# A change to a kernel

A Trainium2 kernel in Tile. Each change is traced through the code before it is run; then its result is given, and at the end why.

## The inputs

From the reference program:

~~~python
D_MODEL = 1024
BATCH = 1
SEQ = 512
DEPTH = 1
DA_HEADS = 8
DA_DK = 64
DA_DV = 2 * DA_DK
Q_BLOCK = 128
ML_HEADS = 4
ML_DK = 128
ML_DV = 256
ML_CHUNK = 128
CONV_K = 4
PEER_HEADS = 8
PEER_TOPK = 16
N_KEYS = 128
N_EXPERTS = N_KEYS * N_KEYS
PEER_DKEY = 128
PEER_CHUNK = 128
DA_QK_W = DA_HEADS * 2 * DA_DK
DA_V_W = DA_HEADS * DA_DV
ML_QK_W = ML_HEADS * ML_DK
ML_V_W = ML_HEADS * ML_DV
IN_SIZES = (DA_QK_W, DA_QK_W, DA_V_W, ML_QK_W, ML_QK_W, ML_V_W, ML_V_W,
            ML_HEADS, ML_HEADS, D_MODEL, D_MODEL)
IN_W = sum(IN_SIZES)
ALPHA = (2 * DEPTH) ** 0.25
BETA = (8 * DEPTH) ** -0.25
LN_EPS = 1e-5
kernel_name = "hybrid_diffattn_mlstm_peer_deepnorm_adaln"
_drawn_inputs = setup_inputs
def setup_inputs(seed: int = 0) -> dict:
    key = jax.random.key(seed)
    ks = jax.random.split(key, 26)
    f32 = jnp.float32
    nrm = lambda k, shape, s: jax.random.normal(k, shape, f32) * s
    gain = lambda k, shape: 1.0 + 0.02 * jax.random.normal(k, shape, f32)
    b_if = jnp.stack([0.1 * jax.random.normal(ks[4], (DEPTH, ML_HEADS), f32),
                      jnp.linspace(3.0, 6.0, ML_HEADS, dtype=f32)[None, :]
                      + 0.1 * jax.random.normal(ks[5], (DEPTH, ML_HEADS), f32)], axis=1)
    return {
        "x": nrm(ks[0], (BATCH, SEQ, D_MODEL), 1.0),
        "c": nrm(ks[1], (BATCH, D_MODEL), 1.0),
        "w_ada": nrm(ks[2], (DEPTH, D_MODEL, 6 * D_MODEL), 0.5 * D_MODEL ** -0.5),
        "b_ada": nrm(ks[3], (DEPTH, 6 * D_MODEL), 0.02),
        "w_in": nrm(ks[6], (DEPTH, D_MODEL, IN_W), D_MODEL ** -0.5),
        "b_if": b_if,
        "conv_w": nrm(ks[7], (DEPTH, CONV_K, 2 * ML_QK_W), CONV_K ** -0.5),
        "conv_b": nrm(ks[8], (DEPTH, 2 * ML_QK_W), 0.02),
        "da_lambda": nrm(ks[9], (DEPTH, 4, DA_DK), 0.1),
        "da_subln_g": gain(ks[10], (DEPTH, DA_DV)),
        "ml_norm_g": gain(ks[11], (DEPTH, ML_V_W)),
        "w_br_attn": nrm(ks[12], (DEPTH, DA_V_W, D_MODEL), BETA * DA_V_W ** -0.5),
        "w_br_mlstm": nrm(ks[13], (DEPTH, ML_V_W, D_MODEL), BETA * ML_V_W ** -0.5),
        "w_out": nrm(ks[14], (DEPTH, D_MODEL, D_MODEL), BETA * D_MODEL ** -0.5),
        "ln1_g": gain(ks[15], (DEPTH, D_MODEL)),
        "ln1_b": nrm(ks[16], (DEPTH, D_MODEL), 0.02),
        "peer_wq": nrm(ks[17], (DEPTH, D_MODEL, PEER_HEADS * PEER_DKEY), D_MODEL ** -0.5),
        "peer_keys": nrm(ks[18], (DEPTH, 2, N_KEYS, PEER_DKEY // 2), (PEER_DKEY // 2) ** -0.5),
        "peer_u": nrm(ks[19], (DEPTH, N_EXPERTS, D_MODEL), D_MODEL ** -0.5),
        "peer_v": nrm(ks[20], (DEPTH, N_EXPERTS, D_MODEL), BETA * PEER_HEADS ** -0.5),
        "ln2_g": gain(ks[21], (DEPTH, D_MODEL)),
        "ln2_b": nrm(ks[22], (DEPTH, D_MODEL), 0.02),
    }
def setup_inputs(seed=0):
    import zlib
    import numpy as np
    out = dict(_drawn_inputs(seed))
    spreads = {}
    factors = {'b_ada': 8.0,
     'b_if': 3.12,
     'conv_w': 5.294,
     'conv_b': 64.0,
     'da_lambda': 8.0,
     'da_subln_g': 61.728,
     'ml_norm_g': 64.0,
     'ln1_g': 7.963,
     'ln1_b': 7.982,
     'ln2_g': 7.468,
     'ln2_b': 7.748,
     'peer_wq': 4.786,
     'peer_keys': 4.757,
     'peer_u': 5.278,
     'peer_v': 4.678}
    for name, (base, spread) in spreads.items():
        noise = np.random.default_rng([zlib.crc32(name.encode()), seed]).standard_normal(out[name].shape)
        drawn = base * np.exp(spread * noise) if base else spread * noise
        out[name] = __import__('jax').numpy.asarray(drawn.astype(out[name].dtype))
    for name, factor in factors.items():
        out[name] = (out[name] * factor).astype(out[name].dtype)
    return out
~~~

## The kernel

This version passes the check below. Parts that the changes do not touch are left out, as marked.

~~~python
import numpy as np
import concourse.bacc as _bacc
import concourse.bass as bass
import concourse.tile as _tile
from concourse import mybir
from concourse.bass_utils import run_bass_kernel_spmd as _run
F32 = mybir.dt.float32
F16 = mybir.dt.float16
BF16 = mybir.dt.bfloat16
U32 = mybir.dt.uint32
AF = mybir.ActivationFunctionType
ALU = mybir.AluOpType
AX = mybir.AxisListType
PSUM = bass.MemoryType.PSUM
DRAM = bass.MemoryType.DRAM
D = 1024
T = 512
NT = 4
NJ = 8
HA = 8
HM = 4
ALPHA = 2.0 ** 0.25
EPS = 1e-5
NEG = -1.0e30
S_ACT = 16.0
S_W = 256.0
S_U = 64.0
S_V = 16.0
S_G = 4096.0
S_AT = 32768.0
S_Y = 4.0
S_WT = 4.0
Z = 1.0 / (S_ACT * S_W)
N1 = 72
OGN = [3, 3, 7, 7]
FILL_A = 2000
FILL_B = 2560
FILL_E = 6000
FILL_M = 1280
FILL_G = 640
FILL_S = 5000
FILL_R = 1600
FILL_H = 7000
DBG = {}
class Ordered:
    def __init__(self, tc):
        self.tc, self.prev = tc, None
    def _link(self, r):
        i = r.ins
        if self.prev is not None:
            self.tc.add_manual_dep(
                i, self.prev.name,
                mybir.DependencyInfo(mybir.DependencyClass.NoSync, mybir.DependencyReason.DATA),
                reason="order")
        self.prev = i
    def matmul(self, *a, **k):
        self._link(self.tc.nc.tensor.matmul(*a, **k))
    def transpose(self, *a, **k):
        self._link(self.tc.nc.tensor.transpose(*a, **k))
def body(tc, x, c, w_ada, b_ada, wz, wif, b_if, conv_w, conv_b, lam, subg, mlg,
         wba, wbm, wout, ln1g, ln1b, wq, keys, u, v, ln2g, ln2b, out):
    nc = tc.nc
    V, A, G = nc.vector, nc.scalar, nc.gpsimd
    pool = tc.tile_pool
    P = Ordered(tc)
    def dump(name, ap):
        if name in DBG:
            nc.sync.dma_start(DBG[name], ap)
    with pool(name="cst", bufs=1) as cst, pool(name="wts", bufs=1) as wts, \
# ... lines 70 to 72 left out
        def big(shape, dt, name):
            return bg.tile(shape, dt, name=name, tag="big", bufs=4)
        def t4(name, shape=(128, 1024), dt=F32):
            return wk.tile(list(shape), dt, name=name, tag="t4", bufs=4)
        def t2(name, shape=(128, T), dt=F32):
            return wk.tile(list(shape), dt, name=name, tag="t2", bufs=6)
        def small(name, n, bufs=4, dt=F32):
            return wk.tile([128, n], dt, name=name, tag=name, bufs=bufs)
        def ps_mm():
            return psp.tile([128, 512], F32, name="mm", tag="mm", bufs=2)
        def ps_s():
            return psp.tile([128, 512], F32, name="s", tag="s", bufs=3)
        def ps_tr():
            return psp.tile([128, 4, 128], F32, name="tr", tag="tr", bufs=2)
        def ps_o():
            return psp.tile([128, 512], F32, name="o", tag="o", bufs=1)
        jp = cst.tile([128, 128], F32, name="jp")
        G.iota(jp, pattern=[[1, 128]], base=0, channel_multiplier=-1,
               allow_small_or_imprecise_dtypes=True)
        ident = cst.tile([128, 128], F32, name="ident")
        V.tensor_scalar(ident, jp, 0.0, None, op0=ALU.is_equal)
        identb = cst.tile([128, 128], BF16, name="identb")
        V.tensor_scalar(identb, jp, 0.0, None, op0=ALU.is_equal)
        tri = cst.tile([128, 128], F32, name="tri")
        V.tensor_scalar(tri, jp, 0.0, None, op0=ALU.is_ge)
        negm = cst.tile([128, 128], BF16, name="negm")
        V.tensor_scalar(negm, jp, 0.0, NEG, op0=ALU.is_gt, op1=ALU.mult)
        ones = cst.tile([128, 128], F32, name="ones")
        V.memset(ones, 1.0)
        mhalf = cst.tile([128, 16], F32, name="mhalf")
        V.memset(mhalf, -0.5)
        def rsqrt(o, i):
            G.tensor_tensor(o, i, mhalf[:, :i.shape[1]], op=ALU.pow)
        def split(hi, lo, src, scale):
            A.activation(hi, src, AF.Copy, scale=scale)
            V.scalar_tensor_tensor(lo, src, scale, hi, op0=ALU.mult, op1=ALU.subtract)
        def load_w(piece, scale):
            raw = wts.tile([128, 1024], F32, name="raw", tag="raw", bufs=3)
            nc.sync.dma_start(raw, piece)
            hi = wts.tile([128, 1024], F16, name="whi", tag="whi", bufs=8)
            lo = wts.tile([128, 1024], F16, name="wlo", tag="wlo", bufs=8)
            split(hi, lo, raw, scale)
            return hi, lo
        def mm3_one(ps, op, first, last):
            ah, al, bh, bl = op
            P.matmul(ps, ah, bh, start=first, stop=False)
            P.matmul(ps, ah, bl, start=False, stop=False)
            P.matmul(ps, al, bh, start=False, stop=last)
        def mm3(ps, ops):
            n = len(ops)
            for i, op in enumerate(ops):
                mm3_one(ps, op, i == 0, i == n - 1)
        def mm3_gen(ps, ops):
            n = len(ops)
            for i, op in enumerate(ops):
                mm3_one(ps, op, i == 0, i == n - 1)
                yield 3 * op[2].shape[-1] / 2.4
        class Filler:
            def __init__(self):
                self.q = []
                self.done = set()
            def add(self, key, gen):
                self.q.append((key, gen))
            def step(self):
                while self.q:
                    key, g = self.q[0]
                    r = next(g, None)
                    if r is not None:
                        return r
                    self.done.add(key)
                    self.q.pop(0)
                return None
            def run(self, ns):
                while ns > 0:
                    r = self.step()
                    if r is None:
                        return
                    ns -= r
            def need(self, key):
                while key not in self.done:
                    if self.step() is None:
                        assert key in self.done, key
            def drain(self):
                while self.step() is not None:
                    pass
        F = Filler()
        def ln_stats(xt):
            st = wk.tile([128, 2, 6], F32, name="bst", tag="bst", bufs=2)
            for k in range(2):
                V.bn_stats(st[:, k], xt[:, k * 512:(k + 1) * 512])
            mv = small("mv", 2)
            V.bn_aggr(mv, st)
            ve = small("ve", 1)
            V.tensor_scalar(ve, mv[:, 1:2], EPS, None, op0=ALU.add)
            rs = small("rs", 1)
            rsqrt(rs, ve)
            return mv[:, 0:1], rs
        def normed(o, xt):
            mu, rs = ln_stats(xt)
            V.tensor_scalar(o, xt, mu, rs, op0=ALU.subtract, op1=ALU.mult)
        def normed_act(o, xt):
            mu, rs = ln_stats(xt)
            nb = small("nb", 1)
            V.scalar_tensor_tensor(nb, mu, -1.0, rs, op0=ALU.mult, op1=ALU.mult)
            A.activation(o, xt, AF.Identity, scale=rs, bias=nb)
        def zops(w, a, lo=0, hi=T):
            return [(w[0][:, j * 128:(j + 1) * 128], w[1][:, j * 128:(j + 1) * 128],
                     a[:, 0, j, lo:hi], a[:, 1, j, lo:hi]) for j in range(NJ)]
        def tok_op(a, w, j, t):
            ts = slice(t * 128, (t + 1) * 128)
            cs = slice((j % 2) * 512, (j % 2 + 1) * 512)
            return (a[:, 0, j, ts], a[:, 1, j, ts], w[j // 2][0][:, cs], w[j // 2][1][:, cs])
        cb = t4("cb")
        nc.sync.dma_start(cb, c.to_broadcast([128, 1024]))
        nx = big([128, NT, 1024], F32, "nx")
        for t in range(NT):
            nc.sync.dma_start(nx[:, t], x[t * 128:(t + 1) * 128])
        badac = cst.tile([128, 48], F32, name="badac")
        nc.sync.dma_start(badac, b_ada)
        def mod_cols(k, name, plus):
            return (cst.tile([128, 8], F32, name="mr" + name),
                    cst.tile([128, 8], F32, name="mc" + name), k, plus)
        def mod_col(m, j, w=None):
            raw_, o, k, plus = m
            if w is None:
                w = wts.tile([128, 1024], F32, name="wad", tag="raw", bufs=3)
            nc.sync.dma_start(w, w_ada[8 * k + j])
            V.scalar_tensor_tensor(w, w, 0.5, silc, op0=ALU.mult, op1=ALU.mult,
                                   accum_out=raw_[:, j:j + 1])
            V.scalar_tensor_tensor(o[:, j:j + 1], raw_[:, j:j + 1], plus,
                                   badac[:, 8 * k + j:8 * k + j + 1], op0=ALU.add, op1=ALU.add)
# ... lines 204 to 209 left out
        def mod_apply(hT, j, ps, sc, sh, lo=0, hi=T):
            f = t2("hf")
            n = hi - lo
            A.activation(f[:, :n], ps, AF.Identity, scale=sc[1][:, j:j + 1], bias=sh[1][:, j:j + 1])
            split(hT[:, 0, j, lo:hi], hT[:, 1, j, lo:hi], f[:, :n], S_ACT)
        def gate_row(m, r):
            for hf in range(2):
                ps = ps_tr()
                for j in range(4):
                    P.transpose(ps[:, j], m[1][:, 4 * hf + j:4 * hf + j + 1].to_broadcast([128, 128]),
                                ident)
                A.activation(r[:, hf * 512:(hf + 1) * 512], ps.rearrange("p a b -> p (a b)"), AF.Copy)
        with pool(name="fr", bufs=1) as fr:
            silc = fr.tile([128, 1024], F32, name="silc")
# ... lines 224 to 228 left out
            vA = keep.tile([128, 2, NT, 1024], F16, name="vA", tag="kA")
            def ev_v(t, b, ps):
                s = slice(b * 512, (b + 1) * 512)
                split(vA[:, 0, t, s], vA[:, 1, t, s], ps, Z * S_ACT)
# ... lines 233 to 235 left out
            def first_j(j):
                for (b, t), ps in zip(first, fps):
                    mm3_one(ps, tok_op(h1T, wv[b], j, t), j == 0, j == NJ - 1)
# ... lines 239 to 259 left out
            ld = cst.tile([128, 8], F32, name="ld")
# ... lines 261 to 268 left out
            ikl = cst.tile([128, 1], F32, name="ikl")
            V.tensor_scalar(ikl, ld[:, 5:6], 1.0, 512.0, op0=ALU.add, op1=ALU.mult)
            alf = cst.tile([128, 2], F32, name="alf")
            V.reciprocal(alf[:, 0:1], ikl)
            V.tensor_mul(alf[:, 1:2], ld[:, 4:5], alf[:, 0:1])
            sg = cst.tile([128, 1], F32, name="sg")
# ... lines 275 to 278 left out
            wifs = cst.tile([128, 2, 8, 8], F16, name="wifs")
            split(wifs[:, 0], wifs[:, 1], wifr.rearrange("p (a b) -> p a b", a=8), S_W)
            bifr = cst.tile([128, 8], F32, name="bifr")
            nc.sync.dma_start(bifr, b_if.to_broadcast([128, 8]))
            cw = cst.tile([128, 8, 4], F32, name="cw")
            nc.sync.dma_start(cw, conv_w)
            V.tensor_scalar(cw, cw, Z, None, op0=ALU.mult)
            cbi = cst.tile([128, 8], F32, name="cbi")
            nc.sync.dma_start(cbi, conv_b)
            mg = cst.tile([128, 8], F32, name="mg")
            nc.sync.dma_start(mg, mlg)
            V.tensor_scalar(mg, mg, 0.5 * S_Y, None, op0=ALU.mult)
            def tok_group(w, t, b, evict):
                ps = ps_mm()
                yield from mm3_gen(ps, [tok_op(h1T, w, j, t) for j in range(NJ)])
                evict(t, b, ps)
            def tok_block(p0, b, evict):
                w = [load_w(wz[p0 + 4 * b + k], S_W) for k in range(4)]
                for t in range(NT):
                    yield from tok_group(w, t, b, evict)
            def col_group(piece, evict):
                ps = ps_mm()
                yield from mm3_gen(ps, zops(load_w(piece, S_W), h1T))
                evict(ps)
            yaT = big([128, 2, HA, T], F16, "yaT")
            Q, K = {}, {}
            def ev_qk(dst, h, nm):
                def f(ps):
                    t_ = fr.tile([128, 2, T], F16, name=nm, tag="qk", bufs=10)
                    split(t_[:, 0], t_[:, 1], ps, Z * S_ACT)
                    dst[h] = t_
                return f
            SCO = 1.0 / (S_AT * S_ACT)
            st_ = {}
            def at_s(h, i):
# ... lines 314 to 316 left out
                if i == 0:
                    st_[h, "sums"] = wk.tile([128, 2, 4], F32, name="sums", tag="sums", bufs=3)
# ... lines 319 to 343 left out
            def at_t(h, i):
                a_ = st_[h, i]
                tp = ps_tr()
                for kt in range(i + 1):
                    P.transpose(tp[:, kt], a_[:, kt * 128:(kt + 1) * 128], ident)
                aT = fr.tile([128, 2, 4, 128], F16, name="aT", tag="aT", bufs=2)
                split(aT[:, 0, :i + 1], aT[:, 1, :i + 1], tp[:, :i + 1], S_AT)
                st_[h, i] = aT
# ... lines 352 to 380 left out
            def at_y(h):
                ob = st_[h, "ob"]
                tp = ps_tr()
                for i in range(NT):
                    P.transpose(tp[:, i], ob[:, i], ident)
                tpf = tp.rearrange("p a b -> p (a b)")
                A.activation(yaT[:, 0, h], tpf, AF.Identity, scale=sg, bias=0.0)
                V.scalar_tensor_tensor(yaT[:, 1, h], tpf, sg, yaT[:, 0, h],
                                       op0=ALU.mult, op1=ALU.subtract)
            vM = keep.tile([128, 2, NT, HM, 258], F16, name="vM", tag="kB")
            V.memset(vM[:, 0, :, :, 256:257], S_ACT)
            V.memset(vM[:, 1, :, :, 256:257], 0.0)
            gt = cst.tile([128, 12, 4, 4], F32, name="gt")
            zif = cst.tile([128, 4, 8], F32, name="zif")
            ac = cst.tile([128, 4, 4, 4], F32, name="ac")
            nMT = fr.tile([4, 512], F32, name="nMT")
# ... lines 397 to 422 left out
            def gates_b():
                ps = ps_mm()
                P.matmul(ps[:, 0:16], tri, lff, start=True, stop=True)
                P.matmul(ps[:, 16:32], ones, lff, start=True, stop=True)
                V.tensor_copy(b_.rearrange("p a b -> p (a b)"), ps[:, 0:16])
                V.tensor_copy(bL.rearrange("p a b -> p (a b)"), ps[:, 16:32])
                V.tensor_sub(al, zif[:, :, 0:4], b_)
                for cp in range(4):
                    V.tensor_copy(ac[:, cp, cp], al[:, cp])
                    for cc in range(cp + 1, 4):
                        V.tensor_add(ac[:, cp, cc], ac[:, cp, cc - 1], bL[:, cc - 1])
                yield 100
            def gates_c():
# ... lines 436 to 441 left out
                MT = t2("MT", (4, 4, 128))
                mp = small("mp", 4, 1)
                for cc in range(4):
                    V.tensor_tensor_scan(MT[:, cc], abT[0][:, cc], abT[0][:, cc],
                                         0.0 if cc == 0 else mp[0:4, cc - 1:cc],
                                         op0=ALU.max, op1=ALU.max)
                    V.tensor_add(mp[0:4, cc:cc + 1], MT[:, cc, 127:128], abT[1][:, cc, 127:128])
                V.tensor_scalar(nMT, MT.rearrange("p a b -> p (a b)"), -1.0, None, op0=ALU.mult)
                yield 500
            def gates_d():
                ps = ps_tr()
                for cc in range(4):
                    P.transpose(ps[:, cc, 0:4], nMT[:, cc * 128:(cc + 1) * 128], ident[0:4, 0:4])
                V.tensor_sub(fl, ps[:, :, 0:4], b_)
                V.tensor_scalar(fl, fl, 88.0, None, op0=ALU.min)
                A.activation(fl, fl, AF.Exp)
                yield 200
            def ev_vm(t, b, ps):
                pv = ps.rearrange("p (a b) -> p a b", a=2)
                split(vM[:, 0, t, 2 * b:2 * b + 2, 0:256], vM[:, 1, t, 2 * b:2 * b + 2, 0:256], pv,
                      Z * S_ACT)
            OG = []
            def ev_o(t, b, ps):
                if not OG:
                    OG.append(big([128, NT, 1024], F32, "og"))
                s = slice(b * 512, (b + 1) * 512)
                A.activation(OG[0][:, t, s], ps, AF.Tanh, scale=0.5 * Z)
                V.tensor_scalar(OG[0][:, t, s], OG[0][:, t, s], 1.0, None, op0=ALU.add)
            MQ, MK, MQK = {}, {}, []
            def ev_conv(dst, h, ch, nm):
                def f(ps):
                    a_ = t2("cva")
                    V.tensor_scalar(a_, ps, cw[:, ch, 3:4], cbi[:, ch:ch + 1], op0=ALU.mult, op1=ALU.add)
                    for d in (1, 2, 3):
                        V.scalar_tensor_tensor(a_[:, d:], ps[:, :T - d], cw[:, ch, 3 - d:4 - d],
                                               a_[:, d:], op0=ALU.mult, op1=ALU.add)
                    th = t2("cvt")
                    A.activation(th, a_, AF.Tanh, scale=0.5)
                    V.scalar_tensor_tensor(a_, th, 1.0, a_, op0=ALU.add, op1=ALU.mult)
                    if not MQK:
                        MQK.append(big([128, 8, 2, T], F16, "mqk"))
                    t_ = MQK[0][:, ch]
                    split(t_[:, 0], t_[:, 1], a_, 0.5 * S_ACT)
                    dst[h] = t_
                return f
            PTs, NUM, YT, YB = {}, {}, {}, {}
            def ml_m(h):
                nM = ps_tr().rearrange("p a b -> p (a b)")
                P.matmul(nM, ident[0:4, h:h + 1].to_broadcast([4, 128]), nMT, start=True, stop=True)
                Es = []
                for cp in range(4):
                    n = 128 * (4 - cp)
                    E = t2("E")
                    for cc in range(cp, 4):
                        V.tensor_scalar(E[:, (cc - cp) * 128:(cc - cp + 1) * 128],
                                        nM[:, cc * 128:(cc + 1) * 128], ac[:, cp, cc, h:h + 1], 0.0,
                                        op0=ALU.add, op1=ALU.min)
                    A.activation(E[:, :n], E[:, :n], AF.Exp)
                    V.tensor_mul(E[:, :128], E[:, :128], tri)
                    Es.append(E)
                PTs[h] = Es
            def ml_s(h, cp):
                q, k = MQ[h], MK[h]
                E = PTs[h][cp]
                n = 128 * (4 - cp)
                sm = ps_s()
                cs = slice(cp * 128, (cp + 1) * 128)
                mm3(sm[:, :n], [(k[:, 0, cs], k[:, 1, cs], q[:, 0, cp * 128:], q[:, 1, cp * 128:])])
                V.scalar_tensor_tensor(E[:, :n], sm[:, :n], 128.0 ** -0.5 / (S_ACT * S_ACT * 16.0),
                                       E[:, :n], op0=ALU.mult, op1=ALU.mult)
                pt = fr.tile([128, 2, T], F16, name="PT", tag="qk", bufs=10)
                split(pt[:, 0, :n], pt[:, 1, :n], E[:, :n], 1.0)
                PTs[h][cp] = pt
            def ml_v(h, cc):
                PT = PTs[h]
                num = ps_s()
                mm3(num[:, :257], [(PT[cp][:, 0, (cc - cp) * 128:(cc - cp + 1) * 128],
                                    PT[cp][:, 1, (cc - cp) * 128:(cc - cp + 1) * 128],
                                    vM[:, 0, cp, h, :257], vM[:, 1, cp, h, :257])
                                   for cp in range(cc + 1)])
                if cc == 0:
                    YB[h] = (t4("ymb", (128, 4, 256)), wk.tile([128, 6, 4], F32, name="q4", tag="q4",
                                                              bufs=2))
                yb, q4 = YB[h]
                A.activation(yb[:, cc], num[:, :256], AF.Copy)
                A.activation(q4[:, 1, cc:cc + 1], num[:, 256:257], AF.Abs)
                sq = small("sqm", 256, 1, BF16)
                A.activation(sq, yb[:, cc], AF.Square, accum_out=q4[:, 0, cc:cc + 1])
# ... lines 530 to 543 left out
            def ml_y(h):
                if not ymTl:
                    ymTl.append(keep.tile([128, 2, 8, T], F16, name="ymT", tag="kA"))
# ... lines 547 to 558 left out
            def merge_gate(j, br):
                def f(ps):
                    g_ = t4("gg", (128, T))
                    A.activation(g_, ps, AF.Tanh, scale=0.5 * Z)
                    gsave[j, br] = g_
                return col_group(wz[48 + 2 * j + br], f)
            def merge_br(j, br):
                w_, src = ((wba, yaT), (wbm, ymTl[0] if ymTl else None))[br]
                ps = ps_s()
                yield from mm3_gen(ps, zops(load_w(w_[j], S_W), src))
                g_ = gsave[j, br]
                V.scalar_tensor_tensor(g_, g_, 1.0, ps, op0=ALU.add, op1=ALU.mult)
                if br == 1:
                    if not yTl:
                        yTl.append(big([128, 2, NJ, T], F16, "yT"))
                    acc = gsave[j, 0]
                    V.tensor_add(acc, acc, g_)
                    split(yTl[0][:, 0, j], yTl[0][:, 1, j], acc, 0.5 / S_W)
            def rest_of_v():
                for t in (2, 3):
                    yield from tok_group(wv[1], t, 1, ev_v)
            cur = {"n": 0, "w": None}
            def next_tok(p0, evict):
                n = cur["n"] % 8
                cur["n"] += 1
                b, t = divmod(n, 4)
                if t == 0:
                    cur["w"] = [load_w(wz[p0 + 4 * b + k], S_W) for k in range(4)]
                yield from tok_group(cur["w"], t, b, evict)
            F.add("v", rest_of_v())
            extra = [("vm", next_tok(24, ev_vm)) for _ in range(8)]
            for m in range(HM):
                extra.append((("mq", m), col_group(wz[40 + 2 * m], ev_conv(MQ, m, m, "mq"))))
                extra.append((("mk", m), col_group(wz[41 + 2 * m], ev_conv(MK, m, 4 + m, "mk"))))
            gates = {0: gates_a, 1: gates_b, 2: gates_c, 3: gates_d}
            for h in range(HA):
                F.add(("q", h), col_group(wz[8 + 2 * h], ev_qk(Q, h, "q")))
                F.add(("k", h), col_group(wz[9 + 2 * h], ev_qk(K, h, "k")))
                if h in gates:
                    F.add("g", gates[h]())
                if h > 0:
                    for e in extra[2 * h - 2:2 * h]:
                        F.add(*e)
            for e in extra[14:]:
                F.add(*e)
            for g in range(8):
                F.add(("og", g), next_tok(32, ev_o))
            F.add("m", merge_gate(0, 0))
            F.add("m", merge_br(0, 0))
            F.add("m", merge_gate(0, 1))
            F.need(("k", 0))
            F.run(FILL_A)
            steps = [(h, i) for h in range(HA) for i in range(NT)]
            for n in range(len(steps) + 6):
                if n < len(steps):
                    h, i = steps[n]
                    F.need(("k", h))
                    at_s(h, i)
                F.run(FILL_B)
                if 0 <= n - 2 < len(steps):
                    at_t(*steps[n - 2])
                F.run(FILL_B)
# ... lines 621 to 645 left out
            dump("ymT", ymTl[0])
            for j in range(NJ):
                if j > 0:
                    F.add("m", merge_gate(j, 0))
# ... lines 650 to 652 left out
                for m in (gt1, sc2, sh2, gt2):
                    mod_col(m, j)
                F.drain()
            yT = yTl[0]
            dump("yT", yT)
            rows = big([128, 3, 1024], F32, "rows")
            g1r, lg, lb = rows[:, 0], rows[:, 1], rows[:, 2]
            nc.sync.dma_start(lg, ln1g.to_broadcast([128, 1024]))
            nc.sync.dma_start(lb, ln1b.to_broadcast([128, 1024]))
            ax1 = keep.tile([128, NT, 1024], F32, name="ax1", tag="kA")
            h2T = keep.tile([128, 2, NJ, T], F16, name="h2T", tag="kB")
            wo = [load_w(wout[k], S_W) for k in range(8)]
            n2 = big([128, NT, 1024], F32, "n2")
            def out_tile(t):
                xt = t4("xt2")
                nc.sync.dma_start(xt, x[t * 128:(t + 1) * 128])
                pre = t4("pre")
                for b in range(2):
                    s = slice(b * 512, (b + 1) * 512)
                    ps = ps_mm()
                    mm3(ps, [tok_op(yT, wo[4 * b:4 * b + 4], j, t) for j in range(NJ)])
                    if t == 0 and b == 0:
                        gate_row(gt1, g1r)
                    V.scalar_tensor_tensor(pre[:, s], ps, 1.0 / (S_Y * S_W), g1r[:, s],
                                           op0=ALU.mult, op1=ALU.mult)
                    V.scalar_tensor_tensor(pre[:, s], xt[:, s], ALPHA, pre[:, s],
                                           op0=ALU.mult, op1=ALU.add)
                normed(pre, pre)
                V.tensor_mul(pre, pre, lg)
                V.tensor_add(pre, pre, lb)
                normed(n2[:, t], pre)
                A.activation(ax1[:, t], pre, AF.Copy, scale=ALPHA)
            def h2_part(t0, t1):
                for j in range(NJ):
                    ps = ps_tr()
                    for t in range(t0, t1):
                        P.transpose(ps[:, t], n2[:, t, j * 128:(j + 1) * 128], ident)
                    mod_apply(h2T, j, ps[:, t0:t1].rearrange("p a b -> p (a b)"), sc2, sh2,
                              t0 * 128, t1 * 128)
            for t in range(NT):
                out_tile(t)
                if t == 2:
                    h2_part(0, 2)
            dump("ax1", ax1)
            qT = big([128, 8, 2, T], F16, "qT")
            early = []
            for h in range(4):
                w = load_w(wq[h], S_W)
                ps = ps_mm() if h < 2 else ps_s()
                mm3(ps[:, :256], zops(w, h2T, 0, 256))
                early.append((w, ps))
            for t in (2, 3):
                h2_part(t, t + 1)
                for w, ps in early:
                    mm3(ps[:, t * 128:(t + 1) * 128], zops(w, h2T, t * 128, (t + 1) * 128))
            dump("h2T", h2T)
            for h in range(8):
                if h < 4:
                    ps = early[h][1]
                else:
                    ps = ps_mm()
                    mm3(ps, zops(load_w(wq[h], S_W), h2T))
                split(qT[:, h, 0], qT[:, h, 1], ps, Z * S_ACT)
        actd = dr.tile([N1 // 2, 128, 2 * T], F32, name="actd")
        gd = dr.tile([16, 128, T, 8], F32, name="gd")
        RU = 1.0 / (S_ACT * S_U)
        def u_gen(i2, dst):
            ps = ps_mm()
            yield from mm3_gen(ps, zops(load_w(u[i2], S_U), h2T))
            A.activation(dst, ps, AF.Gelu, scale=RU)
        with pool(name="rt", bufs=1) as rt:
            def rtile(name, shape, dt=F32, bufs=2):
                return rt.tile(shape, dt, name=name, tag=name, bufs=bufs)
            iot = rtile("iot", [128, 128, 16], F16, 1)
            G.iota(iot, pattern=[[1, 128], [0, 16]], base=0, channel_multiplier=0,
                   allow_small_or_imprecise_dtypes=True)
            iob = cst.tile([128, 128], F16, name="iob")
            G.iota(iob, pattern=[[1, 128]], base=0, channel_multiplier=0,
                   allow_small_or_imprecise_dtypes=True)
            ij = cst.tile([128, 16, 16], F16, name="ij")
# ... lines 733 to 736 left out
            kT = cst.tile([128, 2, 128], F16, name="kT")
            split(kT[:, 0], kT[:, 1], kr, S_ACT)
            def u_pair(k):
                a = t4("ast", (128, 2, T))
                for i in range(2):
                    yield from u_gen(2 * k + i, a[:, i])
                G.dma_start(actd[k], a.rearrange("p a b -> p (a b)"))
            for k in range(N1 // 2):
                F.add(("u", k), u_pair(k))
            def top16(vals, idx, src, work):
                V.max(vals[:, 0:8], src)
                V.max_index(idx[:, 0:8], vals[:, 0:8], src)
                V.match_replace(work, vals[:, 0:8], src, imm_value=-3.0e38)
                V.max(vals[:, 8:16], work)
                V.max_index(idx[:, 8:16], vals[:, 8:16], work)
            SB = {}
            def scores(t, hq, p):
                ts = slice(t * 128, (t + 1) * 128)
                r = slice(64 * p, 64 * p + 64)
                ps = ps_s()
                for k in range(4):
                    h = 4 * hq + k
                    mm3(ps[:, k * 128:(k + 1) * 128], [(qT[r, h, 0, ts], qT[r, h, 1, ts],
                                                       kT[r, 0], kT[r, 1])])
                sb = t2("sb", (128, 4, 128))
                A.activation(sb, ps.rearrange("p (a b) -> p a b", a=4), AF.Copy,
                             scale=1.0 / (S_ACT * S_ACT))
                SB[t, hq, p] = sb
            banks = [(hq, p) for hq in range(2) for p in range(2)]
            def route(t):
# ... lines 767 to 827 left out
                for g in range(9):
                    nxt = None
                    if g < 8:
# ... lines 831 to 834 left out
                        B = oh[:, 2].rearrange("p (t i) -> p t i", t=16)
# ... lines 836 to 845 left out
                    if pend is not None:
                        pg, o1, ah, B = pend
                        half = stg[0][:, (pg % 2) * 2048:(pg % 2 + 1) * 2048]
                        st = half.rearrange("p (b t e) -> p b t e", b=16, t=16)
                        for q4 in range(4):
                            ps = ps_tr()
                            for k in range(4):
                                tt = 4 * q4 + k
                                P.matmul(ps[:, k], ah[:, :, tt], B[:, tt], start=True, stop=False)
                                P.matmul(ps[:, k], o1[:, :, tt], B[:, tt], start=False, stop=True)
                            A.activation(st[:, :, 4 * q4:4 * q4 + 4, :],
                                         ps.rearrange("p t (b e) -> p b t e", b=16), AF.Copy,
                                         scale=1.0 / S_G)
                            F.run(FILL_G)
                        t0 = t * 128 + 16 * pg
                        G.dma_start(gd[:, :, t0:t0 + 16, :].rearrange("b p t e -> p b t e"), st)
                    pend = nxt
                    yield FILL_R if g else FILL_H
            stg = [big([128, 4096], F32, "gstage")]
            for t in range(NT):
                for ns in route(t):
                    F.run(ns)
            F.drain()
        with pool(name="vp", bufs=1) as vp:
            acc = big([128, NT, 1024], F32, "acc")
            RV = 1.0 / (S_WT * S_V)
            order = list(range(N1 // 4, 32)) + list(range(N1 // 4))
            AT, GB = {}, {}
            def u_round(q_):
                at = vp.tile([128, 4, T], F32, name="at", tag="at", bufs=2)
                AT[q_] = at
                if q_ < N1 // 4:
                    for k in range(2):
                        nc.sync.dma_start(at[:, 2 * k:2 * k + 2].rearrange("p a b -> p (a b)"),
                                          actd[2 * q_ + k])
                else:
                    for i in range(4):
                        for _ in u_gen(4 * q_ + i, at[:, i]):
                            pass
            def v_round(q_, first, last):
                blk = q_ // 2
                if blk not in GB:
                    gt_ = big([128, T, 8], F32, "gblk")
                    nc.sync.dma_start(gt_, gd[blk])
                    GB.clear()
                    GB[blk] = gt_
                gt_, at = GB[blk], AT[q_]
                ops = []
                for i in range(4):
                    V.tensor_tensor(at[:, i], at[:, i], gt_[:, :, 4 * (q_ % 2) + i], op=ALU.mult)
                    w = vp.tile([128, 2, T], F16, name="w", tag="w", bufs=6)
                    split(w[:, 0], w[:, 1], at[:, i], S_WT)
                    ops.append((w, load_w(v[4 * q_ + i], S_V)))
                for t in range(NT):
                    ts = slice(t * 128, (t + 1) * 128)
                    for b in range(2):
                        s = slice(b * 512, (b + 1) * 512)
                        ps = ps_s()
                        mm3(ps, [(w[:, 0, ts], w[:, 1, ts], vv[0][:, s], vv[1][:, s])
                                 for w, vv in ops])
                        if first:
                            A.activation(acc[:, t, s], ps, AF.Copy, scale=RV)
                        elif last:
                            V.scalar_tensor_tensor(ps, ps, RV, g2r[:, s], op0=ALU.mult, op1=ALU.mult)
                            V.tensor_add(acc[:, t, s], acc[:, t, s], ps)
                        else:
                            V.scalar_tensor_tensor(acc[:, t, s], ps, RV, acc[:, t, s],
                                                   op0=ALU.mult, op1=ALU.add)
                    if last:
                        o = t4("fo")
                        normed(o, acc[:, t])
                        V.tensor_mul(o, o, lg)
                        V.tensor_add(o, o, lb)
                        nc.sync.dma_start(out[0, t * 128:(t + 1) * 128], o)
            u_round(order[0])
            for n, q_ in enumerate(order):
                if n + 1 < len(order):
                    u_round(order[n + 1])
                if n == len(order) - 2:
                    rows = big([128, 3, 1024], F32, "rows2")
                    g2r, lg, lb = rows[:, 0], rows[:, 1], rows[:, 2]
                    nc.sync.dma_start(lg, ln2g.to_broadcast([128, 1024]))
                    nc.sync.dma_start(lb, ln2b.to_broadcast([128, 1024]))
                    gate_row(gt2, g2r)
                if n == len(order) - 1:
                    for t in range(NT):
                        V.tensor_mul(acc[:, t], acc[:, t], g2r)
                        V.tensor_add(acc[:, t], acc[:, t], ax1[:, t])
                v_round(q_, n == 0, n == len(order) - 1)
def layout(x, c, w_ada, b_ada, w_in, b_if, conv_w, conv_b, da_lambda, da_subln_g, ml_norm_g,
           w_br_attn, w_br_mlstm, w_out, ln1_g, ln1_b, peer_wq, peer_keys, peer_u, peer_v,
           ln2_g, ln2_b):
    a = lambda t: np.ascontiguousarray(np.asarray(t))
    def colT(w):
        n = w.shape[1] // 128
        return a(w.reshape(8, 128, n, 128).transpose(2, 1, 0, 3).reshape(n, 128, 1024))
    def colB(w):
        n = w.shape[1] // 512
        return a(w.reshape(4, 2, 128, n, 512).transpose(3, 0, 2, 1, 4).reshape(4 * n, 128, 1024))
    w = np.asarray(w_in)[0]
    qT, kT = colT(w[:, 0:1024]), colT(w[:, 1024:2048])
    mq, mk = colT(w[:, 3072:3584]), colT(w[:, 3584:4096])
    ga, gm = colT(w[:, 6152:7176]), colT(w[:, 7176:8200])
    inter = lambda p, q: np.stack([p, q], axis=1).reshape(-1, 128, 1024)
    wz = np.concatenate([colB(w[:, 2048:3072]), inter(qT, kT), colB(w[:, 4096:5120]),
                         colB(w[:, 5120:6144]), inter(mq, mk), inter(ga, gm)])
    u = np.asarray(peer_u)[0].reshape(128, 128, 8, 128)
# ... lines 953 to 975 left out
_NAMES = ["x", "c", "w_ada", "b_ada", "wz", "wif", "b_if", "conv_w", "conv_b", "lam", "subg",
          "mlg", "wba", "wbm", "wout", "ln1g", "ln1b", "wq", "keys", "u", "v", "ln2g", "ln2b"]
def kernel(**inputs):
    arrs = layout(**inputs)
    nc = _bacc.Bacc("TRN2", target_bir_lowering=False, num_devices=1)
    aps = [nc.dram_tensor(f"in_{n}_dram", t.shape, mybir.dt.from_np(t.dtype),
                          kind="ExternalInput").ap() for n, t in zip(_NAMES, arrs)]
    out = nc.dram_tensor("out_0_dram", (1, T, D), F32, kind="ExternalOutput").ap()
    with _tile.TileContext(nc) as tc:
        body(tc, *aps, out)
    r = _run(nc, [{f"in_{n}_dram": t for n, t in zip(_NAMES, arrs)}], core_ids=[0])
    return r.results[0]["out_0_dram"]
~~~

## The check

Each version is built for the chip and then run in the instruction-level simulator with its race detector on. The run must end, and the outputs must be finite and agree with the reference within bounds. A version can fail by a data race, a semaphore race, a deadlock, NaN or inf, wrong values, a read of memory that it has not written, or a refusal by the build. The simulator fills memory that was never written with NaN and refuses most reads of bytes that still belong to an earlier tile. Tile gives a tile its slot at its first write; tiles of one tag take their slots in the order in which the code first writes them, while other ready work may be reordered; a deadlock over slots is found when the kernel is built.

## Change 1, to the kernel above

~~~diff
--- before.py
+++ after.py
@@ -38,7 +38,7 @@
 FILL_E = 6000
 FILL_M = 1280
 FILL_G = 640
-FILL_S = 5000
+FILL_S = 4700
 FILL_R = 1600
 FILL_H = 7000
 DBG = {}
@@ -95,6 +95,8 @@
         V.tensor_scalar(identb, jp, 0.0, None, op0=ALU.is_equal)
         tri = cst.tile([128, 128], F32, name="tri")
         V.tensor_scalar(tri, jp, 0.0, None, op0=ALU.is_ge)
+        negT = cst.tile([128, 128], F32, name="negT")
+        V.tensor_scalar(negT, jp, 0.0, NEG, op0=ALU.is_lt, op1=ALU.mult)
         negm = cst.tile([128, 128], BF16, name="negm")
         V.tensor_scalar(negm, jp, 0.0, NEG, op0=ALU.is_gt, op1=ALU.mult)
         ones = cst.tile([128, 128], F32, name="ones")
@@ -106,9 +108,11 @@
         def split(hi, lo, src, scale):
             A.activation(hi, src, AF.Copy, scale=scale)
             V.scalar_tensor_tensor(lo, src, scale, hi, op0=ALU.mult, op1=ALU.subtract)
-        def load_w(piece, scale):
+        def load_w(piece, scale, cols=None):
             raw = wts.tile([128, 1024], F32, name="raw", tag="raw", bufs=3)
             nc.sync.dma_start(raw, piece)
+            if cols is not None:
+                V.tensor_mul(raw, raw, cols)
             hi = wts.tile([128, 1024], F16, name="whi", tag="whi", bufs=8)
             lo = wts.tile([128, 1024], F16, name="wlo", tag="wlo", bufs=8)
             split(hi, lo, raw, scale)
@@ -170,6 +174,10 @@
         def normed(o, xt):
             mu, rs = ln_stats(xt)
             V.tensor_scalar(o, xt, mu, rs, op0=ALU.subtract, op1=ALU.mult)
+        def ln_affine(o, xt, g, b):
+            mu, rs = ln_stats(xt)
+            V.scalar_tensor_tensor(o, xt, mu, g, op0=ALU.subtract, op1=ALU.mult)
+            V.scalar_tensor_tensor(o, o, rs, b, op0=ALU.mult, op1=ALU.add)
         def normed_act(o, xt):
             mu, rs = ln_stats(xt)
             nb = small("nb", 1)
@@ -471,7 +479,7 @@
             def ev_conv(dst, h, ch, nm):
                 def f(ps):
                     a_ = t2("cva")
-                    V.tensor_scalar(a_, ps, cw[:, ch, 3:4], cbi[:, ch:ch + 1], op0=ALU.mult, op1=ALU.add)
+                    A.activation(a_, ps, AF.Identity, scale=cw[:, ch, 3:4], bias=cbi[:, ch:ch + 1])
                     for d in (1, 2, 3):
                         V.scalar_tensor_tensor(a_[:, d:], ps[:, :T - d], cw[:, ch, 3 - d:4 - d],
                                                a_[:, d:], op0=ALU.mult, op1=ALU.add)
@@ -490,14 +498,14 @@
                 P.matmul(nM, ident[0:4, h:h + 1].to_broadcast([4, 128]), nMT, start=True, stop=True)
                 Es = []
                 for cp in range(4):
-                    n = 128 * (4 - cp)
                     E = t2("E")
-                    for cc in range(cp, 4):
-                        V.tensor_scalar(E[:, (cc - cp) * 128:(cc - cp + 1) * 128],
-                                        nM[:, cc * 128:(cc + 1) * 128], ac[:, cp, cc, h:h + 1], 0.0,
-                                        op0=ALU.add, op1=ALU.min)
-                    A.activation(E[:, :n], E[:, :n], AF.Exp)
-                    V.tensor_mul(E[:, :128], E[:, :128], tri)
+                    V.scalar_tensor_tensor(E[:, :128], nM[:, cp * 128:(cp + 1) * 128],
+                                           ac[:, cp, cp, h:h + 1], negT, op0=ALU.add, op1=ALU.add)
+                    A.activation(E[:, :128], E[:, :128], AF.Exp)
+                    for cc in range(cp + 1, 4):
+                        A.activation(E[:, (cc - cp) * 128:(cc - cp + 1) * 128],
+                                     nM[:, cc * 128:(cc + 1) * 128], AF.Exp,
+                                     bias=ac[:, cp, cc, h:h + 1])
                     Es.append(E)
                 PTs[h] = Es
             def ml_s(h, cp):
@@ -586,9 +594,11 @@
                     cur["w"] = [load_w(wz[p0 + 4 * b + k], S_W) for k in range(4)]
                 yield from tok_group(cur["w"], t, b, evict)
             F.add("v", rest_of_v())
-            extra = [("vm", next_tok(24, ev_vm)) for _ in range(8)]
+            extra = []
             for m in range(HM):
+                extra.append(("vm", next_tok(24, ev_vm)))
                 extra.append((("mq", m), col_group(wz[40 + 2 * m], ev_conv(MQ, m, m, "mq"))))
+                extra.append(("vm", next_tok(24, ev_vm)))
                 extra.append((("mk", m), col_group(wz[41 + 2 * m], ev_conv(MK, m, 4 + m, "mk"))))
             gates = {0: gates_a, 1: gates_b, 2: gates_c, 3: gates_d}
             for h in range(HA):
@@ -670,41 +680,53 @@
                 for b in range(2):
                     s = slice(b * 512, (b + 1) * 512)
                     ps = ps_mm()
-                    mm3(ps, [tok_op(yT, wo[4 * b:4 * b + 4], j, t) for j in range(NJ)])
+                    yield from mm3_gen(ps, [tok_op(yT, wo[4 * b:4 * b + 4], j, t)
+                                            for j in range(NJ)])
                     if t == 0 and b == 0:
                         gate_row(gt1, g1r)
                     V.scalar_tensor_tensor(pre[:, s], ps, 1.0 / (S_Y * S_W), g1r[:, s],
                                            op0=ALU.mult, op1=ALU.mult)
                     V.scalar_tensor_tensor(pre[:, s], xt[:, s], ALPHA, pre[:, s],
                                            op0=ALU.mult, op1=ALU.add)
-                normed(pre, pre)
-                V.tensor_mul(pre, pre, lg)
-                V.tensor_add(pre, pre, lb)
+                ln_affine(pre, pre, lg, lb)
                 normed(n2[:, t], pre)
                 A.activation(ax1[:, t], pre, AF.Copy, scale=ALPHA)
-            def h2_part(t0, t1):
+            def h2_part(t0, t1, ns):
                 for j in range(NJ):
                     ps = ps_tr()
                     for t in range(t0, t1):
                         P.transpose(ps[:, t], n2[:, t, j * 128:(j + 1) * 128], ident)
                     mod_apply(h2T, j, ps[:, t0:t1].rearrange("p a b -> p (a b)"), sc2, sh2,
                               t0 * 128, t1 * 128)
-            for t in range(NT):
-                out_tile(t)
-                if t == 2:
-                    h2_part(0, 2)
-            dump("ax1", ax1)
-            qT = big([128, 8, 2, T], F16, "qT")
+                    F.run(ns)
+                F.drain()
             early = []
-            for h in range(4):
+            def q_first(h):
                 w = load_w(wq[h], S_W)
                 ps = ps_mm() if h < 2 else ps_s()
-                mm3(ps[:, :256], zops(w, h2T, 0, 256))
                 early.append((w, ps))
-            for t in (2, 3):
-                h2_part(t, t + 1)
-                for w, ps in early:
-                    mm3(ps[:, t * 128:(t + 1) * 128], zops(w, h2T, t * 128, (t + 1) * 128))
+                yield from mm3_gen(ps[:, :256], zops(w, h2T, 0, 256))
+            def q_more(h, t):
+                w, ps = early[h]
+                ts = slice(t * 128, (t + 1) * 128)
+                yield from mm3_gen(ps[:, ts], zops(w, h2T, t * 128, (t + 1) * 128))
+            qT = big([128, 8, 2, T], F16, "qT")
+            for t in range(NT):
+                F.add(("out", t), out_tile(t))
+                if t == 3:
+                    F.run(3000)
+                    h2_part(0, 2, 900)
+            dump("ax1", ax1)
+            for h in range(4):
+                F.add("q", q_first(h))
+            F.run(3000)
+            h2_part(2, 3, 900)
+            for h in range(4):
+                F.add("q", q_more(h, 2))
+            h2_part(3, 4, 640)
+            for h in range(4):
+                F.add("q", q_more(h, 3))
+            F.drain()
             dump("h2T", h2T)
             for h in range(8):
                 if h < 4:
@@ -740,7 +762,7 @@
                 a = t4("ast", (128, 2, T))
                 for i in range(2):
                     yield from u_gen(2 * k + i, a[:, i])
-                G.dma_start(actd[k], a.rearrange("p a b -> p (a b)"))
+                nc.scalar.dma_start(actd[k], a.rearrange("p a b -> p (a b)"))
             for k in range(N1 // 2):
                 F.add(("u", k), u_pair(k))
             def top16(vals, idx, src, work):
@@ -858,7 +880,7 @@
                                          scale=1.0 / S_G)
                             F.run(FILL_G)
                         t0 = t * 128 + 16 * pg
-                        G.dma_start(gd[:, :, t0:t0 + 16, :].rearrange("b p t e -> p b t e"), st)
+                        nc.scalar.dma_start(gd[:, :, t0:t0 + 16, :].rearrange("b p t e -> p b t e"), st)
                     pend = nxt
                     yield FILL_R if g else FILL_H
             stg = [big([128, 4096], F32, "gstage")]
@@ -895,7 +917,7 @@
                     V.tensor_tensor(at[:, i], at[:, i], gt_[:, :, 4 * (q_ % 2) + i], op=ALU.mult)
                     w = vp.tile([128, 2, T], F16, name="w", tag="w", bufs=6)
                     split(w[:, 0], w[:, 1], at[:, i], S_WT)
-                    ops.append((w, load_w(v[4 * q_ + i], S_V)))
+                    ops.append((w, load_w(v[4 * q_ + i], S_V, g2r if last else None)))
                 for t in range(NT):
                     ts = slice(t * 128, (t + 1) * 128)
                     for b in range(2):
@@ -905,23 +927,18 @@
                                  for w, vv in ops])
                         if first:
                             A.activation(acc[:, t, s], ps, AF.Copy, scale=RV)
-                        elif last:
-                            V.scalar_tensor_tensor(ps, ps, RV, g2r[:, s], op0=ALU.mult, op1=ALU.mult)
-                            V.tensor_add(acc[:, t, s], acc[:, t, s], ps)
                         else:
                             V.scalar_tensor_tensor(acc[:, t, s], ps, RV, acc[:, t, s],
                                                    op0=ALU.mult, op1=ALU.add)
                     if last:
                         o = t4("fo")
-                        normed(o, acc[:, t])
-                        V.tensor_mul(o, o, lg)
-                        V.tensor_add(o, o, lb)
+                        ln_affine(o, acc[:, t], lg, lb)
                         nc.sync.dma_start(out[0, t * 128:(t + 1) * 128], o)
             u_round(order[0])
             for n, q_ in enumerate(order):
                 if n + 1 < len(order):
                     u_round(order[n + 1])
-                if n == len(order) - 2:
+                if n == len(order) - 3:
                     rows = big([128, 3, 1024], F32, "rows2")
                     g2r, lg, lb = rows[:, 0], rows[:, 1], rows[:, 2]
                     nc.sync.dma_start(lg, ln2g.to_broadcast([128, 1024]))
~~~

### Trace

1. The diff, hunk by hunk.
   - `FILL_S` becomes 4700: filler pacing only.
   - `negT`: new 512-byte `cst` tile.
   - `load_w(..., cols)`: optional in-place `V.tensor_mul(raw, raw, cols)`, tag `raw`.
   - `ln_affine`: new two-instruction layer norm.
   - `ev_conv`: first tap moves to `A.activation`, reading an `mm` PSUM bank.
   - `ml_m`: the add/min, exp and `tri` multiply become STT with `negT`, then Exp with bias (tags `t2`, `tr`).
   - `extra`: `vm` groups interleave with `mq`/`mk` (tags `whi`, `wlo`, `big`).
   - `out_tile` becomes a generator; `h2_part` gains `ns`; `q_first` and `q_more` are new (tiles `n2`, `h2T`, `qT`, tags `mm`, `s`, `tr`).
   - Stores of `actd` and `gd` move to `nc.scalar`.
   - The last `v_round` folds `g2r` into `v`; `rows2` is made at `len(order) - 3`.

2. `negT`. `jp` is column minus partition, so `is_lt` then `mult` by NEG gives -1e30 below the diagonal and zero elsewhere. The old mask `tri` kept `jp >= 0`, so the same entries survive. `V.scalar_tensor_tensor(E[:, :128], nM[...], ac[...], negT, ...)` has one PSUM tensor, one SBUF tensor and a [P,1] scalar, which obeys the one-PSUM-input limit that the Trainium skill's PSUM page states. Exp of about -1e30 gives 0.

3. Can the dropped `min 0.0` overflow Exp? `MT` is a running max that includes the key's own entry, carried by `mp` as max plus the chunk's last `abT[1]`. `ac[:, cp, cc]` adds `bL` chunk by chunk in the same order, and `nMT` is minus `MT`. With `gates_c` partly left out, the printed recurrence puts kept sums at most at zero plus rounding. Blocks with `cc > cp` hold only earlier keys, so they need no mask. For `cp=0` the written columns are 0..127, then 128..511; for `cp=3` only 0..127, matching `n=128`. No gap in `E` that `ml_s` reads.

4. `ev_conv`. `A.activation(a_, ps, AF.Identity, scale=cw..., bias=cbi...)` computes scale times input plus bias, the same affine. Both pointers are fp32 [128,1]. The three V taps read the same bank afterwards and update `a_`, so the dependency through `a_` and the bank orders them.

5. `extra` order. Entries are vm0, mq0, vm1, mk0, ..., vm7, mk3. `next_tok` counts when it first runs, so vm0..3 still use one weight set, and all eight precede `og`. Between vm0 and vm3 come mq0, q2, k2, mk0, q3, k3, mq1, q4, k4: nine one-piece loads while 4 of 8 `whi` slots are held. Would a strict rotation deadlock? The `acc` tile stays live through sixteen `gblk` tiles in the four `big` slots, which a strict rotation could not serve, so slots come from whichever is free. Four remaining slots serve the single loads.

6. Does `vM` stay ready? The `vm` groups now interleave with `mq`/`mk`, so a need on `("mk", h)` with h below 3 no longer implies all eight. `F.need(("k", 7))` at step 28 forces entries 0..11, hence vm0..5. The queue then has vm6, mq3, vm7, mk3. Each costs 8 × 640 = 5120 ns, and each later step runs two `FILL_B` amounts, 5120 ns. Ten steps remain, so all four finish before the loop ends. Where the left-out lines start `ml_v` is not visible, so nothing is claimed for them beyond that.

7. `out_tile` with the filler. The previous loop ends each trip with `F.drain()`, so the queue is empty here. Calling a generator function runs none of its body, and `F.add` only appends. The new loop is `F.add(("out", t), out_tile(t))`, with `if t == 3:` then `F.run(3000)` and `h2_part(0, 2, 900)`. At t = 0, 1, 2 no step runs. Question: has `n2[:, 0]` been written when `h2_part` begins?

8. Counting. Each yield of `mm3_gen` is 3 × 512 / 2.4 = 640 ns. `F.run(3000)` goes 3000, 2360, 1720, 1080, 440, -200: five steps. These are five of the eight operations of tile 0, `b = 0`. One tile has two halves of eight, sixteen yields, and only the `next` after the sixteenth reaches `ln_affine(pre, pre, lg, lb)` and `normed(n2[:, t], pre)`. So neither `n2[:, 0]` nor `n2[:, 1]` has been written when `h2_part` starts.

9. First trip of `h2_part(0, 2, 900)`, j=0: `P.transpose(ps[:, t], n2[:, t, j * 128:(j + 1) * 128], ident)` for t=0 and 1. The tile `n2` has had no write at all, and so no slot. `F.run(900)` comes after `mod_apply` and takes two steps. Middle trip j=3: eleven steps have run before it, tile 0 still unfinished. After trip j=5, seventeen steps have been made; the seventeenth finishes tile 0 and enters tile 1. Last trip j=7: `n2[:, 1]` is still unwritten. The `F.drain()` closing `h2_part` comes after all those reads.

10. Could something else close it? No `F.need(("out", 1))` stands between add and transpose, although the keys exist. Tile derives dependencies from program order, so a read traced before the write is ordered before it, not after; `P` also chains the TensorE instructions as traced. The later `normed(n2[:, t], pre)` cannot supply the data. The suspicion stands: a read of a tile that nothing has written.

11. The remaining head code. After the first `h2_part` drains, all out tiles are done. `q_first` groups are drained before `h2_part(2, 3)` ends, so `early` has four entries when `q_more` runs. Their `start=True` clears bits in the shared bank, but the earlier column groups are closed, and data is not cleared. Two `mm` and two of three `s` banks are held, and no other filler work wants `mm`.

12. DMAs. `actd` and `gd` stores are fp32 to fp32, so HWDGE needs no cast. The `gd` store has 16 runs for each of 128 partitions, about 128 per engine over 16 engines, under the 65,535 limit of the skill's DMA page.

13. Tail. The final order is q=15, 16, 17 at n=29, 30, 31. Moving `rows2` to n=29 still puts it after `gblk` for block 7 (n=28) and before block 8 (n=30), so big-tile order is unchanged; `acc`, two `gblk` and `rows2` fit four slots. `g2r` is evaluated only when `last`, and `v` columns are model columns, so scaling `raw` by `g2r` equals the old product. `acc` is multiplied by `g2r` and given `ax1` before the last round. `ln_affine` gives (x - mu)·g·rs + b, the same algebra.

14. Weighing. The algebra changes hold as printed. The unsynchronised `F.run(3000)` before `h2_part(0, 2, 900)` is certain on every schedule: five of sixteen steps of tile 0 precede transposes of tiles 0 and 1. The expected failure is the read of unwritten `n2`; NaN on the way would be the consequence, and a refusal of the slotless read at build the other face of the same fault.

Verdict before the run: it reads memory that it has not written, or goes out of bounds (chance of passing: 3 in 100).

### Result

The version produced NaN or inf.

~~~text
NonfiniteError: h2T_5268 has 32052 nonfinite elements, 97.81494140625%
~~~

## Trying a fix

Steps 8 to 10 found it. The message's 32052 elements at 97.81494140625% make 32768, or 128 by 256: one `h2T` half written by `h2_part(0, 2, 900)`. A repair must finish ("out", 1) first. The 716 finite elements stay unexplained.

~~~diff
--- before.py
+++ after.py
@@ -715,4 +715,5 @@
                 F.add(("out", t), out_tile(t))
                 if t == 3:
+                    F.need(("out", 1))
                     F.run(3000)
                     h2_part(0, 2, 900)
~~~

`F.need` ends only after tiles 0 and 1 have passed `normed(n2[:, t], pre)`, so every transpose in `h2_part(0, 2, 900)` is traced after its source. Tiles 2 and 3 still fill that part, and its drain ends them before `h2_part(2, 3, 900)`. The `q` groups follow their own columns of `h2T`. No tile or slot is added. What remains is a fault in routing or the tail that the nonfinite values hid; step 13 found none. Chance of passing: 88 in 100.

The patched version passed the check.

The pass confirms that finishing ("out", 1) first removes the fault; the patched version was not run on a chip. It cures the fault without excess order: the transposes need tiles 0 and 1, and tiles 2 and 3 still run between them. A `F.need(("out", t))` before each transpose in `h2_part` would also do. The other hunks passed together and are not proven singly.

## Why change 1 failed

The deciding rule comes from the code: a generator does no work until stepped, so the reads are issued before the writes. The original kernel was protected because it called `out_tile(t)` directly for tiles 0 to 2 before `h2_part(0, 2)`. Whether NaN fill or leftover bytes overflowing F16 made the values is not shown. A chip would read wrong bytes as well; no chip run was made.

The trace in hindsight. The cause was right, though the unwritten read was forecast as the first report. Steps 7 to 9 decided it, and their recount holds. Step 14's other face, "a refusal of the slotless read at build", did not occur; the version built and ran. The patched version settles in the simulator the doubts of steps 3, 5, 6 and 11. Steps 3 and 6 leaned on left-out lines, as they said. No second fault showed once the first was mended.

To carry over. When a directly called function becomes a generator queued on a filler, count the steps run before the first reader of its output, and look for a drain or a need between them.
